# Folding the attention-output, merge and MLP hand-off counts onto fewer semaphores

A Trainium2 kernel in raw Bass, reviewed for correctness before it was run.

## The reference

~~~python
import jax, jax.numpy as jnp
from jax import lax
import numpy as np
D_MODEL = 1024
BATCH = 1
SEQ = 512
DEPTH = 1
A_HEADS = 8
A_HEAD_DIM = 64
A_WIDTH = A_HEADS * A_HEAD_DIM
Q_LORA_RANK = 256
IDX_HEADS = 4
IDX_DIM = 64
TOPK_MAX = 256
Q_BLOCK = 128
B_WIDTH = 512
B_EXPAND = 128
B_HEADS = B_WIDTH // B_EXPAND
B_HEAD_V = B_WIDTH // B_HEADS
CHUNK = 16
D_FF = 4 * D_MODEL
EPS = 1e-6
COL_SIZES = (Q_LORA_RANK, A_WIDTH, A_WIDTH, IDX_DIM, IDX_HEADS,
             B_WIDTH, B_WIDTH, B_WIDTH, B_WIDTH, D_MODEL, D_MODEL)
D_IN = sum(COL_SIZES)
kernel_name = 'hybrid_dsa_hgrn2_gated_block'
def rms_norm(x, g):
    xf = x.astype(jnp.float32)
    y = xf * lax.rsqrt(jnp.mean(xf * xf, axis=-1, keepdims=True) + EPS)
    return (y * g.astype(jnp.float32)).astype(x.dtype)
def split_cols(t, sizes):
    points, acc = [], 0
    for s in sizes[:-1]:
        acc += s
        points.append(acc)
    return jnp.split(t, points, axis=-1)
def dsa_attention(q, k, v, q_idx, k_idx, w_idx):
    B, L = q.shape[0], q.shape[1]
    topk = min(TOPK_MAX, L // 4)
    nblk = L // Q_BLOCK
    key_pos = jnp.arange(L)
    scale = A_HEAD_DIM ** -0.5
    idx_scale = (IDX_DIM ** -0.5) * (IDX_HEADS ** -0.5)
    k_idx_f = k_idx.astype(jnp.float32)
    def to_blocks(t):
        return t.reshape((B, nblk, Q_BLOCK) + t.shape[2:]).swapaxes(0, 1)
    def block(args):
        qb, qib, wb, start = args
        q_pos = start + jnp.arange(Q_BLOCK)
        causal = key_pos[None, :] <= q_pos[:, None]
        rel = jax.nn.relu(jnp.einsum('bthd,bsd->bths', qib.astype(jnp.float32), k_idx_f))
        score = jnp.einsum('bth,bths->bts', wb.astype(jnp.float32) * idx_scale, rel)
        score = jnp.where(causal[None], score, -jnp.inf)
        top_val, top_idx = lax.top_k(score, topk)
        valid = top_val > -jnp.inf
        kg = jax.vmap(lambda kb, ib: kb[ib])(k, top_idx)
        vg = jax.vmap(lambda vb, ib: vb[ib])(v, top_idx)
        logits = jnp.einsum('bthd,btkhd->bhtk', qb.astype(jnp.float32), kg.astype(jnp.float32)) * scale
        logits = jnp.where(valid[:, None], logits, -jnp.inf)
        p = jax.nn.softmax(logits, axis=-1)
        o = jnp.einsum('bhtk,btkhd->bthd', p, vg.astype(jnp.float32))
        return o.astype(q.dtype)
    starts = jnp.arange(nblk) * Q_BLOCK
    out = lax.map(block, (to_blocks(q), to_blocks(q_idx), to_blocks(w_idx), starts))
    return out.swapaxes(0, 1).reshape(B, L, A_WIDTH)
def hgrn2_chunkwise(q, f_logit, i, lb):
    B, L, H, dk = q.shape
    dv = i.shape[-1]
    n = L // CHUNK
    lbh = lb.reshape(H, dk).astype(jnp.float32)
    f = lbh + (1.0 - lbh) * jax.nn.sigmoid(f_logit.astype(jnp.float32))
    k = 1.0 - f
    log_f = jnp.log(f)
    def chunks(t):
        return t.reshape(B, n, CHUNK, H, t.shape[-1])
    qc, kc, vc, gc = chunks(q.astype(jnp.float32)), chunks(k), chunks(i.astype(jnp.float32)), chunks(log_f)
    b = jnp.cumsum(gc, axis=2)
    b_end = b[:, :, -1]
    causal = jnp.tril(jnp.ones((CHUNK, CHUNK), dtype=bool))
    diff = b[:, :, :, None] - b[:, :, None, :]
    decay = jnp.exp(jnp.where(causal[None, None, :, :, None, None], diff, -jnp.inf))
    attn = jnp.einsum('bnthd,bnshd,bntshd->bnhts', qc, kc, decay)
    o_intra = jnp.einsum('bnhts,bnshv->bnthv', attn, vc)
    kv = jnp.einsum('bnshd,bnshv->bnhdv', kc * jnp.exp(b_end[:, :, None] - b), vc)
    def step(S, inp):
        dec, upd = inp
        return dec[..., None] * S + upd, S
    S0 = jnp.zeros((B, H, dk, dv), jnp.float32)
    _, S_prev = lax.scan(step, S0, (jnp.exp(b_end).swapaxes(0, 1), kv.swapaxes(0, 1)))
    S_prev = S_prev.swapaxes(0, 1)
    o_inter = jnp.einsum('bnthd,bnhdv->bnthv', qc * jnp.exp(b), S_prev)
    return (o_intra + o_inter).reshape(B, L, H, dv)
def setup_inputs(seed: int = 0) -> dict:
    key = jax.random.key(seed)
    ks = jax.random.split(key, 24)
    f32 = jnp.float32
    def nrm(k, shape, fan_in):
        return jax.random.normal(k, shape, f32) * (fan_in ** -0.5)
    def gain(k, shape):
        return 1.0 + 0.05 * jax.random.normal(k, shape, f32)
    def bias(k, shape, s=0.01):
        return s * jax.random.normal(k, shape, f32)
    return {
        'x': jax.random.normal(ks[0], (BATCH, SEQ, D_MODEL), f32),
        'c': jax.random.normal(ks[1], (BATCH, D_MODEL), f32),
        'w_ada': nrm(ks[2], (DEPTH, D_MODEL, 6 * D_MODEL), D_MODEL),
        'b_ada': bias(ks[3], (DEPTH, 6 * D_MODEL), 0.02),
        'norm1_g': gain(ks[4], (DEPTH, D_MODEL)),
        'w_in': nrm(ks[5], (DEPTH, D_MODEL, D_IN), D_MODEL),
        'q_lat_norm_g': gain(ks[6], (DEPTH, Q_LORA_RANK)),
        'w_uq': nrm(ks[7], (DEPTH, Q_LORA_RANK, A_WIDTH), Q_LORA_RANK),
        'w_uq_idx': nrm(ks[8], (DEPTH, Q_LORA_RANK, IDX_HEADS * IDX_DIM), Q_LORA_RANK),
        'q_norm_g': gain(ks[9], (DEPTH, A_HEAD_DIM)),
        'k_norm_g': gain(ks[10], (DEPTH, A_HEAD_DIM)),
        'k_idx_norm_g': gain(ks[11], (DEPTH, IDX_DIM)),
        'hgrn_lb': 0.5 * jax.random.normal(ks[12], (DEPTH + 1, B_WIDTH), f32),
        'hgrn_o_norm_g': gain(ks[13], (DEPTH, B_WIDTH)),
        'w_proj_a': nrm(ks[14], (DEPTH, A_WIDTH, D_MODEL), A_WIDTH),
        'w_proj_b': nrm(ks[15], (DEPTH, B_WIDTH, D_MODEL), B_WIDTH),
        'w_out': nrm(ks[16], (DEPTH, D_MODEL, D_MODEL), D_MODEL),
        'norm2_g': gain(ks[17], (DEPTH, D_MODEL)),
        'w_mlp1': nrm(ks[18], (DEPTH, D_MODEL, D_FF), D_MODEL),
        'b_mlp1': bias(ks[19], (DEPTH, D_FF)),
        'w_mlp2': nrm(ks[20], (DEPTH, D_FF, D_MODEL), D_FF),
        'b_mlp2': bias(ks[21], (DEPTH, D_MODEL)),
    }
def reference(x, c, w_ada, b_ada, norm1_g, w_in, q_lat_norm_g, w_uq, w_uq_idx, q_norm_g, k_norm_g,
              k_idx_norm_g, hgrn_lb, hgrn_o_norm_g, w_proj_a, w_proj_b, w_out, norm2_g,
              w_mlp1, b_mlp1, w_mlp2, b_mlp2):
    B, L = x.shape[0], x.shape[1]
    lb_all = jnp.cumsum(jax.nn.softmax(hgrn_lb.astype(jnp.float32), axis=0), axis=0)
    c_act = jax.nn.silu(c)
    for l in range(DEPTH):
        mod = c_act @ w_ada[l] + b_ada[l]
        shift1, scale1, gate1, shift2, scale2, gate2 = jnp.split(mod, 6, axis=-1)
        h = rms_norm(x, norm1_g[l]) * (1.0 + scale1[:, None]) + shift1[:, None]
        proj = h @ w_in[l]
        (q_lat, a_k, a_v, k_idx, w_idx, b_q, b_f, b_i, b_g, gate_a, gate_b) = split_cols(proj, COL_SIZES)
        q_lat = rms_norm(q_lat, q_lat_norm_g[l])
        a_q = rms_norm((q_lat @ w_uq[l]).reshape(B, L, A_HEADS, A_HEAD_DIM), q_norm_g[l])
        a_k = rms_norm(a_k.reshape(B, L, A_HEADS, A_HEAD_DIM), k_norm_g[l])
        a_v = a_v.reshape(B, L, A_HEADS, A_HEAD_DIM)
        q_idx = (q_lat @ w_uq_idx[l]).reshape(B, L, IDX_HEADS, IDX_DIM)
        k_idx = rms_norm(k_idx, k_idx_norm_g[l])
        out_a = dsa_attention(a_q, a_k, a_v, q_idx, k_idx, w_idx)
        hq = jax.nn.silu(b_q).reshape(B, L, B_HEADS, B_EXPAND)
        hf = b_f.reshape(B, L, B_HEADS, B_EXPAND)
        hi = b_i.reshape(B, L, B_HEADS, B_HEAD_V)
        o_b = hgrn2_chunkwise(hq, hf, hi, lb_all[l]).astype(x.dtype)
        o_b = rms_norm(o_b, hgrn_o_norm_g[l].reshape(B_HEADS, B_HEAD_V)).reshape(B, L, B_WIDTH)
        out_b = o_b * jax.nn.silu(b_g)
        merged = jax.nn.sigmoid(gate_a) * (out_a @ w_proj_a[l]) + jax.nn.sigmoid(gate_b) * (out_b @ w_proj_b[l])
        x = x + gate1[:, None] * (merged @ w_out[l])
        h2 = rms_norm(x, norm2_g[l]) * (1.0 + scale2[:, None]) + shift2[:, None]
        y = jnp.square(jax.nn.relu(h2 @ w_mlp1[l] + b_mlp1[l])) @ w_mlp2[l] + b_mlp2[l]
        x = x + gate2[:, None] * y
    return x
_drawn_inputs = setup_inputs
def setup_inputs(seed=0):
    import zlib
    import numpy as np
    out = dict(_drawn_inputs(seed))
    spreads = {}
    factors = {'norm1_g': 3.087,
     'q_lat_norm_g': 7.025,
     'q_norm_g': 8.0,
     'k_norm_g': 8.0,
     'k_idx_norm_g': 7.707,
     'hgrn_lb': 5.504,
     'hgrn_o_norm_g': 4.594,
     'b_mlp1': 25.038,
     'b_mlp2': 199.248,
     'norm2_g': 4.742}
    for name, (base, spread) in spreads.items():
        noise = np.random.default_rng([zlib.crc32(name.encode()), seed]).standard_normal(out[name].shape)
        drawn = base * np.exp(spread * noise) if base else spread * noise
        out[name] = __import__('jax').numpy.asarray(drawn.astype(out[name].dtype))
    for name, factor in factors.items():
        out[name] = (out[name] * factor).astype(out[name].dtype)
    return out
~~~

## The kernel before

This version passed the check below.

Parts that the change does not touch are left out, as marked.

~~~python
from contextlib import ExitStack
import concourse.bass as bass
from concourse import mybir
F32 = mybir.dt.float32
F32R = mybir.dt.float32r
I8 = mybir.dt.int8
ALU = mybir.AluOpType
ACT = mybir.ActivationFunctionType
P = 128
WS = 4
EPS = 1e-6
MASKED = -3.0e38
TAKEN = -3.4028235e38
TAKEN_BELOW = -3.3e38
FORBID = -1.0e30
def hybrid_block(nc, x, c, w_ada, b_ada, norm1_g, w_in, q_lat_norm_g, w_uq, w_uq_idx, q_norm_g,
                 k_norm_g, k_idx_norm_g, hgrn_lb, hgrn_o_norm_g, w_proj_a, w_proj_b, w_out,
                 norm2_g, w_mlp1, b_mlp1, w_mlp2, b_mlp2, out):
    T, D = x.shape[1], x.shape[2]
    KC = D // P
    TB = T // P
    R = q_lat_norm_g.shape[1]
    AW = w_proj_a.shape[1]
    HD = q_norm_g.shape[1]
    AH = AW // HD
    IH = w_uq_idx.shape[2] // HD
    BW = w_proj_b.shape[1]
    BH = BW // P
    DFF = w_mlp1.shape[2]
    TOPK = min(256, T // 4)
    RC, AC, MH = R // P, AW // P, DFF // P // 2
    assert (KC, TB, RC, AC, BH, IH, TOPK) == (8, 4, 2, 4, 4, 4, P) and 2 * HD == P and MH == 16
    C_QLAT = 0
    C_K = C_QLAT + R
    C_V = C_K + AW
    C_KIDX = C_V + AW
    C_WIDX = C_KIDX + HD
    C_B = C_WIDX + IH
    C_GA = C_B + 4 * BW
    C_GB = C_GA + D
    V_C, V_G1, V_G2, V_QG = 0, 8, 16, 24
    V_B1 = 26
    V_B2 = V_B1 + 2 * MH
    V_BADA = V_B2 + KC
    V_LB = V_BADA + 6 * KC
    V_OG = V_LB + 2 * BH
    V_HQ = V_OG + BH
    V_HK = V_HQ + 1
    assert V_HK == P - 1
    U_KIDX, U_WIDX, U_K, U_UQI, U_V, U_UQ, U_B = 2, 3, 4, 8, 9, 13, 14
    U_M = U_B + 16
    U_O = U_M + 3 * KC
    U_1 = [U_O + KC, U_O + KC + 2 * MH]
    U_2 = [u + MH for u in U_1]
    N_UNITS = U_2[1] + MH
    groups = [1] * N_UNITS
    groups[U_UQI], groups[U_UQ] = 2, 4
    for m in range(KC):
        groups[U_M + 3 * m + 2] = 2
    G = [0]
    for g in groups:
        G.append(G[-1] + g)
    E_O = G[U_M]
    E_1 = [E_O + KC, E_O + 2 * KC + MH]
    E_2 = [e + MH for e in E_1]
    w_in_v = w_in[0].rearrange("(k p) n -> p k n", p=P)
    w_uq_v = w_uq[0].rearrange("(k p) (m n) -> p k m n", p=P, n=P)
    w_uqi_v = w_uq_idx[0].rearrange("(k p) (m n) -> p k m n", p=P, n=P)
    w_pa_v = w_proj_a[0].rearrange("(k p) n -> p k n", p=P)
    w_pb_v = w_proj_b[0].rearrange("(k p) n -> p k n", p=P)
    w_out_v = w_out[0].rearrange("(k p) n -> p k n", p=P)
    w_1_v = w_mlp1[0].rearrange("(k p) n -> p k n", p=P)
    w_2_v = w_mlp2[0].rearrange("(k p) n -> p k n", p=P)
    w_ada_v = w_ada[0].rearrange("(k p) (g n) -> g k p n", p=P, g=3)
    out_v = out[0].rearrange("(b p) (m n) -> m p b n", p=P, n=P)
    with ExitStack() as ctx:
        base = -(-nc.sbuf_base // 32) * 32
        KB = 1024
        at = {}
        def place(name, offset, shape, dt=F32):
            at[name] = nc.alloc_sbuf_tensor_at(name, shape, dt, offset=base + offset)
            return at[name]
        w_raw = place("w_raw", 0, [P, WS, 8, P])
        w_hi = place("w_hi", 16 * KB, [P, WS, 8, P], F32R)
# ... lines 85 to 88 left out
        RB = 96 * KB
        bT = place("bT", RB, [P, 4 * BH, T])
        ada_raw = place("ada_raw", RB, [P, 4, 2048])
        rt_k = place("rt_k", RB, [P, 4, T])
        vT = place("vT", RB + 16 * KB, [P, AC, T])
        ob_hi = place("ob_hi", RB, [P, BH, T], F32R)
        ob_lo = place("ob_lo", RB + 8 * KB, [P, BH, T], F32R)
        u_hi = place("u_hi", RB, [P, MH, T], F32R)
        RA = 128 * KB
        kT = place("kT", RA, [P, AC, T])
        qT = place("qT", RA + 8 * KB, [P, AC, T])
        score = place("score", RA + 16 * KB, [P, TB, T])
        v_nat = place("v_nat", RA + 24 * KB, [P, TB, T])
        i_nat = place("i_nat", RA + 32 * KB, [P, TB, T])
        ada_acc = place("ada_acc", RA, [P, 2048])
        x_nat = place("x_nat", RA + 24 * KB, [P, TB, D])
        oa_hi = place("oa_hi", RA + 8 * KB, [P, AC, T], F32R)
        oa_lo = place("oa_lo", RA, [P, AC, T], F32R)
        sig_a = place("sig_a", RA + 16 * KB, [P, 2, T])
        sig_b = place("sig_b", RA + 20 * KB, [P, 2, T])
        ada_acc2 = place("ada_acc2", RA + 24 * KB, [P, 2, 2048])
        u_lo = place("u_lo", RA, [P, MH, T], F32R)
        RL = 168 * KB
        latT = place("latT", RL, [P, RC, T])
        lat_hi = place("lat_hi", RL + 4 * KB, [P, RC, T], F32R)
        lat_lo = place("lat_lo", RL + 8 * KB, [P, RC, T], F32R)
        kiT = place("kiT", RL + 12 * KB, [P, T])
        wiT = place("wiT", RL + 14 * KB, [P, T])
        qiT = place("qiT", RL + 16 * KB, [P, RC, T])
        sq = place("sq", RL + 20 * KB, [P, 2, T])
        rt = place("rt", RL + 24 * KB, [P, 2, T])
# ... lines 120 to 138 left out
        RC_ = 200 * KB
# ... lines 140 to 153 left out
        EPSC = sc[:, 33:34]
        LBD = sc[:, 34:38]
        A2 = sc[:, 40:48]
        SHIFT1, SCALE1, GATE1, SHIFT2, SCALE2, GATE2 = (mod[:, 8 * i:8 * i + 8] for i in range(6))
        bank = [ctx.enter_context(nc.psum_tensor(f"bank{i}", [P, T], F32)) for i in range(8)]
        def sem(name):
            return ctx.enter_context(nc.semaphore(name))
# ... lines 161 to 170 left out
        ada_used, mod_turned, mod_ready = sem("ada_used"), sem("mod_turned"), sem("mod_ready")
        t_ready, t_hi, t_lo = sem("t_ready"), sem("t_hi"), sem("t_lo")
        group_done, lin_evac = sem("group_done"), sem("lin_evac")
        wi_turned, wi_ready = sem("wi_turned"), sem("wi_ready")
        qk_normed = sem("qk_normed")
        score_done, rel_ready, rel_used = sem("score_done"), sem("rel_ready"), sem("rel_used")
        v_turned, v_ready = sem("v_turned"), sem("v_ready")
        i_turned, i_ready = sem("i_turned"), sem("i_ready")
        hg_sig, hg_gated = sem("hg_sig"), sem("hg_gated")
        lvl_ready, lvl_done, lvl_taken = sem("lvl_ready"), sem("lvl_done"), sem("lvl_taken")
        ks_ready, ks_turned, kn_ready, kv_done, s_ready, o_done = (
            sem("ks_ready"), sem("ks_turned"), sem("kn_ready"), sem("kv_done"), sem("s_ready"),
            sem("o_done"))
        osq_ready, osq_summed, ort_ready, o_ready, obhi_ready, ob_ready = (
            sem("osq_ready"), sem("osq_summed"), sem("ort_ready"), sem("o_ready"), sem("obhi_ready"),
            sem("ob_ready"))
        logit_done, logit_masked, nmax_ready, exp_done, prob_ready = (
            sem("logit_done"), sem("logit_masked"), sem("nmax_ready"), sem("exp_done"),
            sem("prob_ready"))
        prob_turned, probT_ready, pv_done, oahi_ready, oa_ready = (
            sem("prob_turned"), sem("probT_ready"), sem("pv_done"), sem("oahi_ready"), sem("oa_ready"))
        gates_ready, merged_ready = sem("gates_ready"), sem("merged_ready")
        u_hi_ready, u_ready = sem("u_hi_ready"), sem("u_ready")
        y_turned, out_staged = sem("y_turned"), sem("out_staged")
        out_written = [sem("out_written0"), sem("out_written1")]
        block = ctx.enter_context(nc.Block())
        ds = bass.ds
        OFF_Q = [P * b * (b + 1) // 2 for b in range(TB)]
        OFF_K = [0, 512, 896, 1152]
        @block.sync
        def _(sp):
            for k in range(TB):
                sp.dma_start(x_nat[:, k], x[0, k * P:(k + 1) * P, :]).then_inc(x_loaded, 16)
            for k in range(KC):
                if k >= 4:
                    sp.wait_ge(ada_used, k - 3)
                sp.dma_start(ada_raw[:, k % 4], w_ada_v[0, k]).then_inc(ada_loaded[k % 4], 16)
            def load(n, slot, halves):
                if not isinstance(n, int) or n >= WS:
                    sp.wait_ge(lo_ready, n - WS + 1)
                for dst, src in halves:
# ... lines 212 to 218 left out
            load(3, 3, columns(w_in_v, 3, ds(C_WIDX, P)))
            for j in range(AC):
                n = U_K + j
                load(n, n % WS, columns(w_in_v, n % WS, ds(C_K + j * P, P)))
            s = U_UQI % WS
            load(U_UQI, s, [(w_raw[:, s, 4 * k:4 * k + 2], w_uqi_v[:, k]) for k in range(RC)])
            for j in range(AC):
                n = U_V + j
                load(n, n % WS, columns(w_in_v, n % WS, ds(C_V + j * P, P)))
            s = U_UQ % WS
            load(U_UQ, s, [(w_raw[:, s, 4 * k:4 * k + 4], w_uq_v[:, k]) for k in range(RC)])
            with sp.Fori(0, 4) as i:
                for j in range(4):
# ... lines 232 to 244 left out
            with sp.Fori(0, 2) as i:
                for j in range(4):
                    s = (U_O + j) % WS
                    load(4 * i + (U_O + j), s, columns(w_out_v, s, ds(((4 * i + j) * P), P)))
            for half in range(2):
                with sp.Fori(0, 4) as i:
                    for j in range(4):
                        s = (U_1[half] + j) % WS
                        load(4 * i + (U_1[half] + j), s,
                             columns(w_1_v, s, ds(((4 * i + (MH * half + j)) * P), P)))
                with sp.Fori(0, 4) as i:
                    for j in range(4):
                        s = (U_2[half] + j) % WS
                        load(4 * i + (U_2[half] + j), s,
                             columns(w_2_v, s, ds(((2 * i + j // 2) * P), P), MH * half + 8 * (j % 2)))
            for m in range(KC):
                sp.wait_ge(out_staged, m + 1)
# ... lines 262 to 265 left out
        def _(pool):
# ... lines 267 to 283 left out
            for l in range(7):
                H = 1 << l
# ... lines 286 to 295 left out
            def split_lo(n, s):
                pool.wait_ge(hi_ready, n + 1)
                nc.gpsimd.tensor_tensor(w_lo[:, s], w_raw[:, s], w_hi[:, s].bitcast(F32),
                                        ALU.subtract).then_inc(lo_ready, 1)
            with pool.Fori(0, N_UNITS // WS) as i:
                for s in range(WS):
# ... lines 302 to 305 left out
        def _(act):
# ... lines 307 to 379 left out
            take(5, kT[:, 1]); split_hi(9)
            act.wait_ge(t_lo, KC)
            root(2, 10, rt[:, 0], HD)
            act.wait_ge(wi_turned, 1)
# ... lines 384 to 389 left out
            act.wait_ge(lin_evac, 8)
            for j in range(AC):
                square(kT[:, j])
                if j >= 1:
                    root(2 + j, 10 + j, rt_k[:, j - 1], HD)
            root(2 + AC, 10 + AC, rt_k[:, AC - 1], HD)
            nrel = [0]
            def relus(qb):
# ... lines 398 to 412 left out
            take(13, vT[:, 3]); split_hi(16)
            for j in range(AC):
                take(14 + j, qT[:, j])
            split_hi(17)
            for sb in range(TB):
                act.wait_ge(v_turned, sb + 1)
                nc.scalar.activation(v_nat[:, sb], bank[2 + sb][:], ACT.Copy).then_inc(v_ready, 1)
            act.wait_ge(rt_used, 1 + AC)
            def b_blocks(part):
                with act.Fori(0, 2) as i:
# ... lines 423 to 430 left out
            b_blocks(0)
            for j in range(AC):
                square(qT[:, j])
                if j >= 1:
                    root(6 + j, 14 + j, rt_q[:, j - 1], HD)
            root(6 + AC, 14 + AC, rt_q[:, AC - 1], HD)
            b_blocks(1)
            act.wait_ge(lin_evac, G[U_M])
            for sb in range(TB):
                act.wait_ge(i_turned, sb + 1)
                nc.scalar.activation(i_nat[:, sb], bank[2 + sb][:], ACT.Copy).then_inc(i_ready, 1)
            act.wait_ge(rt_used, 1 + 2 * AC)
            for h in range(BH):
                if h >= 1:
# ... lines 445 to 475 left out
                        nc.scalar.activation(prT[:, OFF_K[kb]:OFF_K[kb] + w], bank[2 + kb][:, kb * P:T],
                                             ACT.Copy).then_inc(probT_ready, 1)
                    if (h - 1) % 2 == 1:
                        j = (h - 1) // 2
                        act.wait_ge(pv_done, h)
                        nc.scalar.activation(oa_hi[:, j], bank[j % 2][:], ACT.Copy).then_inc(oahi_ready, 1)
            act.wait_ge(ob_ready, BH)
            with act.Fori(0, 2) as i:
                for m in range(4):
                    for j in range(2):
                        src = w_ada_v[ds(i + 1, 1), 2 * m + j].rearrange("o p n -> p (o n)")
                        act.wait_ge(ada_used, 8 * i + (8 + 2 * m + j - 1))
                        act.dma_start(ada_raw[:, 2 + j], src).then_inc(ada_loaded[2 + j], 16)
                    for j in range(3):
                        n = U_M + 3 * m + j
                        act.wait_ge(group_done, 16 * i + G[n + 1])
                        if j < 2:
                            if j == 0:
                                act.wait_ge(merged_ready, 4 * i + max(m - 1, 0))
                            dst = (sig_a, sig_b)[j]
                            nc.scalar.activation(dst[:, m % 2], bank[4 * (m % 2) + j][:],
                                                 ACT.Sigmoid).then_inc(gates_ready, 1)
                        n4 = n + WS
                        act.wait_ge(w_loaded[n4 % WS], 96 * i + 32 * (n4 // WS + 1))
                        split_hi(None, n4 % WS)
            for m in range(KC):
                act.wait_ge(lin_evac, E_O + m + 1)
                square(xT[:, m], sq_o)
                split_hi(U_O + m + WS)
            root(11, 26, rt_o[:], D)
            for k in range(KC):
                act.wait_ge(t_ready, KC + RC + k + 1)
                nc.scalar.activation(h_hi[:, k], tmp[:, k % 2], ACT.Identity,
                                     bias=SHIFT2[:, k:k + 1]).then_inc(t_hi, 1)
            for half in range(2):
                with act.Fori(0, 4) as i:
                    for j in range(4):
                        n = U_1[half] + j
                        act.wait_ge(group_done, 4 * i + G[n + 1])
                        act.wait_ge(u_ready, 4 * i + max(MH * half + j - 1, 0))
                        nc.scalar.activation(relu_u[:, j % 2], bank[G[n] % 2][:], ACT.Relu,
                                             bias=col[:, ds(4 * i + (V_B1 + MH * half + j), 1)]
                                             ).then_inc(lin_evac, 1)
                        act.wait_ge(lin_evac, 4 * i + (E_1[half] + j + 1))
                        nc.scalar.activation(u_hi[:, ds(4 * i + j, 1)].rearrange("p o t -> p (o t)"),
                                             relu_u[:, j % 2], ACT.Square).then_inc(u_hi_ready, 1)
                        act.wait_ge(w_loaded[n % WS], 32 * i + 32 * (n // WS + 2))
                        split_hi(None, n % WS)
                with act.Fori(0, 3 if half else 4) as i:
                    for j in range(4):
                        n = U_2[half] + j
                        act.wait_ge(group_done, 4 * i + G[n + 1])
                        act.wait_ge(w_loaded[n % WS], 32 * i + 32 * (n // WS + 2))
                        split_hi(None, n % WS)
            for m in range(KC):
                act.wait_ge(y_turned, m + 1)
                if m >= 2:
                    act.wait_ge(out_written[m % 2], 16 * (m // 2))
# ... lines 534 to 536 left out
        def _(dve):
# ... lines 538 to 546 left out
            dve.wait_ge(vec_loaded, 16 * 15)
            step(v.tensor_tensor(LBD, col[:, V_LB:V_LB + BH], col[:, V_LB + BH:V_LB + 2 * BH], ALU.max))
            v.tensor_tensor(LBC, col[:, V_LB:V_LB + BH], LBD, ALU.subtract)
            v.tensor_tensor(OML, col[:, V_LB + BH:V_LB + 2 * BH], LBD, ALU.subtract).then_inc(lb_ready, 1)
            def ada_sum(acc, k, slot, loaded):
                dve.wait_ge(ada_loaded[slot], loaded)
                if k == 0:
                    v.tensor_scalar(acc, ada_raw[:, slot], CA[:, 0:1], None, ALU.mult).then_inc(ada_used, 1)
                else:
                    v.scalar_tensor_tensor(out=acc, in0=ada_raw[:, slot], scalar=CA[:, k:k + 1], in1=acc,
                                           op0=ALU.mult, op1=ALU.add).then_inc(ada_used, 1)
# ... lines 558 to 571 left out
            def scaled(src, g, rr):
                s = nt[0]
                nt[0] += 1
                if s >= 2:
                    dve.wait_ge(t_lo, s - 1)
                v.scalar_tensor_tensor(out=tmp[:, s % 2], in0=src, scalar=g, in1=rr, op0=ALU.mult,
                                       op1=ALU.mult).then_inc(t_ready, 1)
                return s
            def lows(s, shift, hi, lo):
                dve.wait_ge(t_hi, s + 1)
                if shift is None:
                    v.tensor_tensor(lo, tmp[:, s % 2], hi.bitcast(F32), ALU.subtract).then_inc(t_lo, 1)
                else:
                    v.scalar_tensor_tensor(out=lo, in0=tmp[:, s % 2], scalar=shift, in1=hi.bitcast(F32),
                                           op0=ALU.add, op1=ALU.subtract).then_inc(t_lo, 1)
            def norm_split(src, gains, rr, shifts, hi, lo, n):
                prev = None
                for k in range(n + 1):
                    if k < n:
                        s = scaled(src[:, k], gains[:, k:k + 1], rr)
                    if prev is not None:
                        kk = k - 1
                        lows(prev, None if shifts is None else shifts[:, kk:kk + 1], hi[:, kk], lo[:, kk])
                    prev = s
            norm_split(xT, A1, rt[:, 0], SHIFT1, h_hi, h_lo, KC)
            dve.wait_ge(rt_ready, 2)
            step(v.reciprocal(rt[:, 1], rt[:, 1]))
            norm_split(latT, col[:, V_QG:V_QG + RC], rt[:, 1], None, lat_hi, lat_lo, RC)
            def head_norm(j, dst, g, rr):
                dve.wait_ge(rt_ready, j + 1)
# ... lines 602 to 604 left out
            head_norm(2, kiT[:], KIG, rt[:, 0])
            for j in range(AC):
                head_norm(3 + j, kT[:, j], col[:, V_HK:V_HK + 1], rt_k[:, j])
            dve.wait_ge(wi_ready, 1)
            s = 0
            for qb in range(1, TB):
                n = (qb + 1) * P
                for h in range(IH):
                    dve.wait_ge(rel_ready, s + 1)
                    w = wi_nat[:, qb, h:h + 1]
                    if h == 0:
                        v.tensor_scalar(score[:, qb, 0:n], rel[:, s % 2, 0:n], w, None,
                                        ALU.mult).then_inc(rel_used, 1)
                    else:
                        dve.wait_ge(rel_used, s)
                        v.scalar_tensor_tensor(out=score[:, qb, 0:n], in0=rel[:, s % 2, 0:n], scalar=w,
# ... lines 621 to 628 left out
            for i in range(TOPK // 8):
                for r in range(2):
                    for qb in range(1, TB):
                        n = (qb + 1) * P
                        dve.wait_ge(dve_own, base_own + 6 * i + 3 * r + qb - 3)
                        if r == 0:
                            v.max(top8[:, qb - 1], score[:, qb, 0:n]).then_inc(dve_own, 1)
                        else:
                            v.match_replace(score[:, qb, 0:n], top8[:, qb - 1], score[:, qb, 0:n],
                                            TAKEN).then_inc(dve_own, 1)
# ... lines 639 to 644 left out
            step(v.tensor_scalar(score[:, 0, 0:P], causal[:], 0.0, FORBID, ALU.is_lt, ALU.mult))
            for j in range(AC):
                head_norm(7 + j, qT[:, j], col[:, V_HQ:V_HQ + 1], rt_q[:, j])
            dve.wait_ge(rt_used, 1 + 2 * AC)
            nl = [0]
            for h in range(BH):
# ... lines 651 to 667 left out
                def taken(l):
# ... lines 669 to 671 left out
                    if l < 0:
                        v.tensor_tensor(dst, src, ident[:].unsqueeze(1).to_broadcast([P, TB, P]),
                                        ALU.mult).then_inc(lvl_taken, 1)
                    else:
                        dve.wait_ge(lvl_taken, 8 * h + l + 1)
                        v.copy_predicated(dst, lvl_mask[:, l].unsqueeze(1).to_broadcast([P, TB, P]),
                                          src).then_inc(lvl_taken, 1)
                for l in range(7):
                    H = 1 << l
# ... lines 681 to 698 left out
                for b in range(TB - 1):
                    dve.wait_ge(kv_done, (TB - 1) * (h + 1))
                    kv = bank[4][:, b * P:(b + 1) * P]
                    if b == 0:
                        v.tensor_copy(hg_s[:, 0], kv).then_inc(s_ready, 1)
                    else:
                        dve.wait_ge(s_ready, (TB - 1) * h + b)
                        v.scalar_tensor_tensor(out=hg_s[:, b], in0=hg_s[:, b - 1],
# ... lines 707 to 714 left out
                v.tensor_tensor(ob_lo[:, h], hg_t[:], ob_hi[:, h].bitcast(F32),
                                ALU.subtract).then_inc(ob_ready, 1)
            for h in range(AH + 1):
                if h < AH:
                    for qb in range(TB):
                        i = TB * h + qb
                        n = (qb + 1) * P
                        dve.wait_ge(logit_done, i + 1)
                        if h >= 2 and qb == 0:
                            dve.wait_ge(prob_turned, TB * (h - 1))
                        v.tensor_tensor_reduce(
                            out=pr[:, h % 2, OFF_Q[qb]:OFF_Q[qb] + n], in0=bank[6 + i % 2][:, 0:n],
                            in1=score[:, qb, 0:n], scale=1.0, scalar=TAKEN, op0=ALU.add, op1=ALU.max,
                            accum_out=smx[:, 0, h, qb:qb + 1]).then_inc(logit_masked, 1)
                    dve.wait_ge(logit_masked, TB * (h + 1))
                    v.tensor_scalar(smx[:, 1, h], smx[:, 0, h], -(HD ** -0.5), None,
                                    ALU.mult).then_inc(nmax_ready, 1)
                if h >= 2 and h % 2 == 0:
                    j = h // 2 - 1
                    dve.wait_ge(oahi_ready, j + 1)
                    v.tensor_tensor(oa_lo[:, j], bank[j % 2][:], oa_hi[:, j].bitcast(F32),
                                    ALU.subtract).then_inc(oa_ready, 1)
                if h < AH:
                    dve.wait_ge(exp_done, TB * (h + 1))
                    step(v.reciprocal(smx[:, 2, h], smx[:, 2, h]))
                    for qb in range(TB):
                        p = pr[:, h % 2, OFF_Q[qb]:OFF_Q[qb] + (qb + 1) * P]
                        v.tensor_scalar(p, p, smx[:, 2, h, qb:qb + 1], None,
                                        ALU.mult).then_inc(prob_ready, 1)
            with dve.Fori(0, 2) as i:
                for m in range(4):
                    for j in range(2):
                        k = 2 * m + j
                        dve.wait_ge(ada_loaded[2 + j], 64 * i + (32 + 16 * (m + 1)))
                        dve.wait_ge(ada_used, 8 * i + (8 + k))
                        acc = ada_acc2[:, ds(i, 1)].rearrange("p o n -> p (o n)")
                        if k == 0:
                            v.tensor_scalar(acc, ada_raw[:, 2 + j], CA[:, 0:1], None,
                                            ALU.mult).then_inc(ada_used, 1)
                        else:
                            v.scalar_tensor_tensor(out=acc, in0=ada_raw[:, 2 + j], scalar=CA[:, k:k + 1],
                                                   in1=acc, op0=ALU.mult, op1=ALU.add).then_inc(ada_used, 1)
                    dve.wait_ge(gates_ready, 8 * i + (2 * m + 2))
                    dve.wait_ge(group_done, 16 * i + G[U_M + 3 * m + 3])
                    b = 4 * (m % 2)
# ... lines 760 to 772 left out
                    v.tensor_tensor(ml, sig_a[:, m % 2], mh.bitcast(F32),
                                    ALU.subtract).then_inc(merged_ready, 1)
            own[0] += 32
            dve.wait_ge(ada_used, 24)
# ... lines 777 to 785 left out
                v.scalar_tensor_tensor(out=xT[:, m], in0=bank[g % 2][:], scalar=GATE1[:, m:m + 1],
                                       in1=xT[:, m], op0=ALU.mult, op1=ALU.add).then_inc(lin_evac, 1)
            dve.wait_ge(rt_ready, 12)
            step(v.reciprocal(rt_o[:], rt_o[:]))
            norm_split(xT, A2, rt_o[:], SHIFT2, h_hi, h_lo, KC)
            dve.wait_ge(t_lo, 2 * KC + RC)
            for half in range(2):
                with dve.Fori(0, 4) as i:
                    for j in range(4):
                        own0 = own[0] + j
                        dve.wait_ge(lin_evac, 4 * i + (E_1[half] + j + 1))
                        v.tensor_tensor(sqr_u[:, j % 2], relu_u[:, j % 2], relu_u[:, j % 2],
                                        ALU.mult).then_inc(dve_own, 1)
                        dve.wait_ge(dve_own, 4 * i + (own0 + 1))
                        dve.wait_ge(u_hi_ready, 4 * i + (16 * half + j + 1))
                        v.tensor_tensor(u_lo[:, ds(4 * i + j, 1)].rearrange("p o t -> p (o t)"),
                                        sqr_u[:, j % 2],
                                        u_hi[:, ds(4 * i + j, 1)].rearrange("p o t -> p (o t)").bitcast(F32),
                                        ALU.subtract).then_inc(u_ready, 1)
                own[0] += 16
                for m in range(KC):
                    dve.wait_ge(group_done, G[U_2[half]] + 2 * m + 2)
                    if half == 0:
                        step(v.tensor_scalar(sqr_u[:, m % 2], bank[m % 2][:],
                                             col[:, V_B2 + m:V_B2 + m + 1], GATE2[:, m:m + 1], ALU.add,
                                             ALU.mult))
                        v.tensor_tensor(xT[:, m], xT[:, m], sqr_u[:, m % 2], ALU.add).then_inc(lin_evac, 1)
                    else:
                        dve.wait_ge(lin_evac, E_2[0] + KC)
                        v.scalar_tensor_tensor(out=xT[:, m], in0=bank[m % 2][:], scalar=GATE2[:, m:m + 1],
                                               in1=xT[:, m], op0=ALU.mult, op1=ALU.add).then_inc(lin_evac, 1)
        @block.tensor
        def _(pe):
            mm = nc.tensor.matmul
            def product(slot, b, rhs_hi, rhs_lo, js, first=True, last=True, before=None):
                n = len(js)
                for i, j in enumerate(js):
# ... lines 823 to 868 left out
            pe.wait_ge(mod_ready, 1)
            unit(0, before=lambda k: pe.wait_ge(t_lo, k + 1))
            for n in (1, 2, 3, 4):
                unit(n)
            sum_squares(1, RC, ones)
            unit(5)
            sum_squares(2, 1, twins)
# ... lines 876 to 881 left out
            pe.wait_ge(lo_ready, U_UQI + 1)
            pe.wait_ge(t_lo, KC + RC)
            for m in range(2):
                g = G[U_UQI] + m
                pe.wait_ge(lin_evac, g - 1)
                product(U_UQI % WS, g % 2, h_rhs(lat_hi), h_rhs(lat_lo), [4 * k + m for k in range(RC)])
            for j in range(AC):
                sum_squares(3 + j, 1, twins)
            nscore = [0]
# ... lines 891 to 916 left out
            for sb in range(TB):
                for j in range(AC):
                    end = nc.tensor.transpose(bank[2 + sb][:, j * P:(j + 1) * P], vT[:, j, sb * P:(sb + 1) * P],
                                              ident[:])
# ... lines 921 to 929 left out
            b_blocks(0)
            for j in range(AC):
                sum_squares(7 + j, 1, twins)
            b_blocks(1)
# ... lines 934 to 942 left out
            for h in range(BH):
                q = bT[:, h]
                for l in range(-1, 7):
# ... lines 946 to 950 left out
                    for b in range(TB):
                        t = slice(b * P, (b + 1) * P)
                        lhs, rhs = (hg_k[:, t], q[:, t]) if l < 0 else (hg_qk[:, l % 2, t], hg_qk[:, l % 2, t])
                        end = mm(bank[2 + (l + 1) % 2][:, t], lhs, rhs, start=True, stop=True)
                    end.then_inc(lvl_done, 1)
# ... lines 956 to 984 left out
            pe.wait_ge(ob_ready, BH)
            pe.wait_ge(rt_used, 1 + 2 * AC)
            for h in range(AH + 1):
                if h < AH:
# ... lines 989 to 996 left out
                if h >= 1:
                    g = h - 1
                    r = HD * (g % 2)
                    j = g // 2
                    for kb in range(TB):
                        if g:
                            pe.wait_ge(probT_ready, TB * (g - 1) + kb + 1)
                        for qb in range(kb, TB):
                            pe.wait_ge(prob_ready, TB * g + qb + 1)
                            o = OFF_Q[qb] + kb * P
                            end = nc.tensor.transpose(bank[2 + kb][:, qb * P:(qb + 1) * P],
                                                      pr[:, g % 2, o:o + P], ident[:])
                        end.then_inc(prob_turned, 1)
                    if j >= 2:
                        pe.wait_ge(oa_ready, j - 1)
                    for kb in range(TB):
                        pe.wait_ge(probT_ready, TB * g + kb + 1)
                        w = T - kb * P
                        end = mm(bank[j % 2][r:r + HD, kb * P:T], v_nat[:, kb, g * HD:(g + 1) * HD],
                                 prT[:, OFF_K[kb]:OFF_K[kb] + w], start=kb == 0, stop=kb == TB - 1)
                    end.then_inc(pv_done, 1)
            pe.wait_ge(oa_ready, AC)
            with pe.Fori(0, 2) as i:
                for m in range(4):
                    b = 4 * (m % 2)
                    n = U_M + 3 * m
                    pe.wait_ge(merged_ready, 4 * i + max(m - 1, 0))
                    pe.wait_ge(lo_ready, 12 * i + (n + 1))
                    product(n % WS, b, h_rhs(h_hi), h_rhs(h_lo), range(KC))
                    pe.wait_ge(lo_ready, 12 * i + (n + 2))
                    product((n + 1) % WS, b + 1, h_rhs(h_hi), h_rhs(h_lo), range(KC))
                    pe.wait_ge(lo_ready, 12 * i + (n + 3))
                    product((n + 2) % WS, b + 2, h_rhs(oa_hi), h_rhs(oa_lo), range(0, 4))
                    product((n + 2) % WS, b + 3, h_rhs(ob_hi), h_rhs(ob_lo), range(4, 8))
            pe.wait_ge(merged_ready, KC)
            pe.wait_ge(ada_used, 24)
            for j in range(4 * KC):
                end = mm(bank[2][:, j:j + 1], ada_acc2[:, j // 16, (j % 16) * P:(j % 16 + 1) * P],
                         ones[:, 0:1], start=True, stop=True)
            end.then_inc(mod_turned, 1)
            for m in range(KC):
                n = U_O + m
                g = G[n]
                pe.wait_ge(lin_evac, E_O + m - 1)
                pe.wait_ge(lo_ready, n + 1)
                product(n % WS, g % 2, h_rhs(m_hi), h_rhs(m_lo), range(KC))
                if m:
                    sum_square(11, m == 1, False, ones, sq_o)
            sum_square(11, False, True, ones, sq_o)
            pe.wait_ge(t_lo, KC + RC + KC)
            for half in range(2):
                pe.wait_ge(lin_evac, E_1[half])
                with pe.Fori(0, 4) as i:
                    for j in range(4):
                        n = U_1[half] + j
                        g = G[n]
                        pe.wait_ge(lo_ready, 4 * i + (n + 1))
                        pe.wait_ge(lin_evac, 4 * i + (E_1[half] + j - 1))
                        product(n % WS, g % 2, h_rhs(h_hi), h_rhs(h_lo), range(KC))
                pe.wait_ge(u_ready, 16 * (half + 1))
                def down(i, js=range(4)):
                    for j in js:
                        n = U_2[half] + j
                        pe.wait_ge(lo_ready, 4 * i + (n + 1))
                        if j % 2 == 0:
                            pe.wait_ge(lin_evac, 2 * i + (E_2[half] + j // 2 - 1))
                        off = 8 * (j % 2)
                        product(n % WS, j // 2, lambda k, o=off: u_hi[:, o + k], lambda k, o=off: u_lo[:, o + k],
                                range(8), first=j % 2 == 0, last=j % 2 == 1)
                with pe.Fori(0, 4) as i:
                    down(i)
            for m in range(KC):
                pe.wait_ge(lin_evac, E_2[1] + m + 1)
                if m >= 2:
                    pe.wait_ge(out_staged, m - 1)
                for b in range(TB):
                    end = nc.tensor.transpose(bank[2 + m % 2][:, b * P:(b + 1) * P],
                                              xT[:, m, b * P:(b + 1) * P], ident[:])
                end.then_inc(y_turned, 1)
_INS = ['x', 'c', 'w_ada', 'b_ada', 'norm1_g', 'w_in', 'q_lat_norm_g', 'w_uq', 'w_uq_idx', 'q_norm_g',
        'k_norm_g', 'k_idx_norm_g', 'hgrn_lb', 'hgrn_o_norm_g', 'w_proj_a', 'w_proj_b', 'w_out',
        'norm2_g', 'w_mlp1', 'b_mlp1', 'w_mlp2', 'b_mlp2']
def kernel(**inputs):
# ... lines 1080 to 1084 left out
    for name in _INS:
        a = np.ascontiguousarray(inputs[name])
        arrays[f"in_{name}"] = a
        args.append(nc.dram_tensor(f"in_{name}", a.shape, mybir.dt.from_np(a.dtype),
                                   kind="ExternalInput").ap())
    out = nc.dram_tensor("out", inputs["x"].shape, F32, kind="ExternalOutput").ap()
# ... lines 1091 to 1093 left out
~~~

## The change

The change removes the semaphore `u_ready` and lets the MLP's low-part writes continue the count of `t_lo`, which stands at `T_U = 2 * KC + RC` when the MLP starts. It also lets the last two attention low-part writes count on `merged_ready` ahead of the eight merge trips, so that `oa_ready` serves only the first two head pairs. All increments on each shared semaphore come from the vector engine in program order. The waits are shifted by the new base counts, and the separate wait for the attention output before the merge loop goes away.

~~~diff
--- before.py
+++ after.py
@@ -62,8 +62,9 @@
         G.append(G[-1] + g)
     E_O = G[U_M]
     E_1 = [E_O + KC, E_O + 2 * KC + MH]
     E_2 = [e + MH for e in E_1]
+    T_U = 2 * KC + RC
     w_in_v = w_in[0].rearrange("(k p) n -> p k n", p=P)
     w_uq_v = w_uq[0].rearrange("(k p) (m n) -> p k m n", p=P, n=P)
     w_uqi_v = w_uq_idx[0].rearrange("(k p) (m n) -> p k m n", p=P, n=P)
     w_pa_v = w_proj_a[0].rearrange("(k p) n -> p k n", p=P)
@@ -188,10 +189,11 @@
             sem("logit_done"), sem("logit_masked"), sem("nmax_ready"), sem("exp_done"),
             sem("prob_ready"))
         prob_turned, probT_ready, pv_done, oahi_ready, oa_ready = (
             sem("prob_turned"), sem("probT_ready"), sem("pv_done"), sem("oahi_ready"), sem("oa_ready"))
-        gates_ready, merged_ready = sem("gates_ready"), sem("merged_ready")
-        u_hi_ready, u_ready = sem("u_hi_ready"), sem("u_ready")
+        gates_ready = sem("gates_ready")
+        merged_ready = sem("merged_ready")
+        u_hi_ready = sem("u_hi_ready")
         y_turned, out_staged = sem("y_turned"), sem("out_staged")
         out_written = [sem("out_written0"), sem("out_written1")]
         block = ctx.enter_context(nc.Block())
         ds = bass.ds
@@ -490,9 +492,9 @@
                         n = U_M + 3 * m + j
                         act.wait_ge(group_done, 16 * i + G[n + 1])
                         if j < 2:
                             if j == 0:
-                                act.wait_ge(merged_ready, 4 * i + max(m - 1, 0))
+                                act.wait_ge(merged_ready, 4 * i + (m + 1))
                             dst = (sig_a, sig_b)[j]
                             nc.scalar.activation(dst[:, m % 2], bank[4 * (m % 2) + j][:],
                                                  ACT.Sigmoid).then_inc(gates_ready, 1)
                         n4 = n + WS
@@ -511,9 +513,9 @@
                 with act.Fori(0, 4) as i:
                     for j in range(4):
                         n = U_1[half] + j
                         act.wait_ge(group_done, 4 * i + G[n + 1])
-                        act.wait_ge(u_ready, 4 * i + max(MH * half + j - 1, 0))
+                        act.wait_ge(t_lo, 4 * i + (T_U + MH * half + j - 1))
                         nc.scalar.activation(relu_u[:, j % 2], bank[G[n] % 2][:], ACT.Relu,
                                              bias=col[:, ds(4 * i + (V_B1 + MH * half + j), 1)]
                                              ).then_inc(lin_evac, 1)
                         act.wait_ge(lin_evac, 4 * i + (E_1[half] + j + 1))
@@ -732,9 +734,9 @@
                 if h >= 2 and h % 2 == 0:
                     j = h // 2 - 1
                     dve.wait_ge(oahi_ready, j + 1)
                     v.tensor_tensor(oa_lo[:, j], bank[j % 2][:], oa_hi[:, j].bitcast(F32),
-                                    ALU.subtract).then_inc(oa_ready, 1)
+                                    ALU.subtract).then_inc(oa_ready if j < 2 else merged_ready, 1)
                 if h < AH:
                     dve.wait_ge(exp_done, TB * (h + 1))
                     step(v.reciprocal(smx[:, 2, h], smx[:, 2, h]))
                     for qb in range(TB):
@@ -800,9 +802,9 @@
                         dve.wait_ge(u_hi_ready, 4 * i + (16 * half + j + 1))
                         v.tensor_tensor(u_lo[:, ds(4 * i + j, 1)].rearrange("p o t -> p (o t)"),
                                         sqr_u[:, j % 2],
                                         u_hi[:, ds(4 * i + j, 1)].rearrange("p o t -> p (o t)").bitcast(F32),
-                                        ALU.subtract).then_inc(u_ready, 1)
+                                        ALU.subtract).then_inc(t_lo, 1)
                 own[0] += 16
                 for m in range(KC):
                     dve.wait_ge(group_done, G[U_2[half]] + 2 * m + 2)
                     if half == 0:
@@ -1014,22 +1016,21 @@
                         w = T - kb * P
                         end = mm(bank[j % 2][r:r + HD, kb * P:T], v_nat[:, kb, g * HD:(g + 1) * HD],
                                  prT[:, OFF_K[kb]:OFF_K[kb] + w], start=kb == 0, stop=kb == TB - 1)
                     end.then_inc(pv_done, 1)
-            pe.wait_ge(oa_ready, AC)
             with pe.Fori(0, 2) as i:
                 for m in range(4):
                     b = 4 * (m % 2)
                     n = U_M + 3 * m
-                    pe.wait_ge(merged_ready, 4 * i + max(m - 1, 0))
+                    pe.wait_ge(merged_ready, 4 * i + (m + 1))
                     pe.wait_ge(lo_ready, 12 * i + (n + 1))
                     product(n % WS, b, h_rhs(h_hi), h_rhs(h_lo), range(KC))
                     pe.wait_ge(lo_ready, 12 * i + (n + 2))
                     product((n + 1) % WS, b + 1, h_rhs(h_hi), h_rhs(h_lo), range(KC))
                     pe.wait_ge(lo_ready, 12 * i + (n + 3))
                     product((n + 2) % WS, b + 2, h_rhs(oa_hi), h_rhs(oa_lo), range(0, 4))
                     product((n + 2) % WS, b + 3, h_rhs(ob_hi), h_rhs(ob_lo), range(4, 8))
-            pe.wait_ge(merged_ready, KC)
+            pe.wait_ge(merged_ready, KC + 2)
             pe.wait_ge(ada_used, 24)
             for j in range(4 * KC):
                 end = mm(bank[2][:, j:j + 1], ada_acc2[:, j // 16, (j % 16) * P:(j % 16 + 1) * P],
                          ones[:, 0:1], start=True, stop=True)
@@ -1042,9 +1043,9 @@
                 product(n % WS, g % 2, h_rhs(m_hi), h_rhs(m_lo), range(KC))
                 if m:
                     sum_square(11, m == 1, False, ones, sq_o)
             sum_square(11, False, True, ones, sq_o)
-            pe.wait_ge(t_lo, KC + RC + KC)
+            pe.wait_ge(t_lo, T_U)
             for half in range(2):
                 pe.wait_ge(lin_evac, E_1[half])
                 with pe.Fori(0, 4) as i:
                     for j in range(4):
@@ -1052,9 +1053,9 @@
                         g = G[n]
                         pe.wait_ge(lo_ready, 4 * i + (n + 1))
                         pe.wait_ge(lin_evac, 4 * i + (E_1[half] + j - 1))
                         product(n % WS, g % 2, h_rhs(h_hi), h_rhs(h_lo), range(KC))
-                pe.wait_ge(u_ready, 16 * (half + 1))
+                pe.wait_ge(t_lo, T_U + MH * (half + 1))
                 def down(i, js=range(4)):
                     for j in js:
                         n = U_2[half] + j
                         pe.wait_ge(lo_ready, 4 * i + (n + 1))
~~~

## The check

The check is the build for the chip, then a run in the instruction-level simulator with its race detector on. The run must end, and the outputs must be finite and agree with the reference within bounds. The ways it can end:

A. it passes
B. a data race: two accesses to the same memory (SBUF, PSUM or DRAM) that nothing orders, a PSUM bank conflict among them
C. a semaphore race: a wait that different increments can meet, or an increment or clear that is not ordered with a wait and can change what the wait sees
D. deadlock or hang: instructions wait on each other for ever, whether the build finds the cycle, the simulator stops, or the run times out
E. NaN or inf turns up in an output or on the way
F. wrong values: finite, but they differ from the reference by more than the check allows
G. a read of memory that was never written or still holds another tile's data, or an access out of bounds
H. the build refuses the kernel: no space, an operand or instruction that the hardware rules do not allow, or a check of the builder such as low-precision accumulation
I. the chip stops the program with an error

## The review, before the run

**Merge loop, first trip: the riskiest place.** `oa_lo[:, j]` is written on DVE for j = 0..3, at h = 2, 4, 6, 8. After the change, j = 0 and 1 raise `oa_ready` to 2, and j = 2 and 3 raise `merged_ready` to 1 and then 2. The merge trips t = 0..7 then raise it to 3..10.

The old PE code had `pe.wait_ge(oa_ready, AC)` in front of the loop, so all four pairs were finished. That line is gone. Its replacement is `pe.wait_ge(merged_ready, 4 * i + (m + 1))`.

- At i = 0, m = 0 the wait is for 1, which only proves `oa_lo[:, 2]`.
- The old term `max(m - 1, 0)` plus the base of 2 would be 2 here. Dropping the `max` made it 1.
- At m = 1 the wait is 2, which covers j = 3, but one trip too late.

Trip 0 uses these things of pair j = 3:

- `product((n + 1) % WS, b + 1, ...)` writes bank 1. ACT reads `bank[j % 2]` = bank 1 for `oa_hi[:, 3]`, and DVE reads it for `oa_lo[:, 3]`.
- `product((n + 2) % WS, b + 2, h_rhs(oa_hi), h_rhs(oa_lo), range(0, 4))` reads `oa_hi[:, 3]` and `oa_lo[:, 3]`.

Both writers start only after the last `pv_done`, which PE raises immediately before this loop. At that moment `merged_ready` is already 1 from the h = 6 pass, so PE does not stop.

The other waits in trip 0 are `lo_ready` at U_M+1, U_M+2 and U_M+3. The merge loop itself splits only n + WS, from U_M+4 on. Units U_M..U_M+3 were therefore split before it; the lookahead of four (`take(13...)` then `split_hi(16)`) puts that in `b_blocks`, before attention. These waits carry no order from `oa_hi[:, 3]` or `oa_lo[:, 3]`.

The first product into bank 0 takes a while, so the bytes may well be right in time. Nothing orders the accesses, however. The Trainium skill's PSUM page says that accesses of two engines to one bank and quadrant must be guarded by a semaphore.

**Rest of the merge loop.** With base 2, trip t waits for t + 1, which is t - 1 merges. Banks `4 * (m % 2)` were last used by trip t - 2, so t >= 1 is covered. Trip 4 waits for 5, which is three merges, and that is enough. ACT's identical wait protects `sig_a` and `sig_b` with the same numbers. `sig_a` and `sig_b` lie over `score`, whose last reads precede the exponentials that ACT already waited for. After the loop, `KC + 2` = 10 is the true total.

**Bank 0, 2 and 3 in trip 0.** Bank 0 is free once `merged_ready` is 1. Banks 2 and 3 were evacuated by ACT, and PE waited for `probT_ready`.

**oa_ready.** PE waits for j - 1 = 1 and 2 at j = 2 and 3. Both increments still arrive, so there is no hang.

**t_lo.** The norms give 8 + 2 + 8 = 18 = `T_U`. ACT waits for `4 * i + (T_U + MH * half + j - 1)`: 17, 18, 19 and so on. Unit k needs k - 1 finished low parts before `relu_u[:, j % 2]` is reused, and the wait gives exactly that. The first value, 17, is reached before PE can produce the group. PE waits for 34 and 50, which match 18 + 16 and 18 + 32. Earlier waits on `t_lo` ask for at most 18 and keep their meaning.

**Semaphore ownership.** Every visible increment of `t_lo` and `merged_ready` comes from DVE in order, so no foreign increment meets a wait.

**Hang, shapes, numerics.** No wait exceeds its total. No operand, layout or dtype changes, and the arithmetic is the same.

**Least trust:** PE's wait at i = 0, m = 0, value 1 where 2 is needed.

A 4%, B 87%, C 4%, D 2%, E 0.5%, F 1.5%, G 0.5%, H 0.3%, I 0.2%.
Forecast: B

## The result

The version failed with a data race.

~~~text
PsumBankConflict: PSUM bank conflict (core 0): PE WRITE(bank1) and the earlier DVE READ(bank1) both use PSUM bank 1, partitions 0-31, and nothing orders them: the earlier instruction is DVE instruction #489 and engine PE is only synchronized with DVE instructions through #488. Two engines may not access one 2048-byte PSUM bank within the same 32-partition quadrant at the same time, reads included and whether or not their bytes overlap (here partitions 0-127 on DVE and 0-127 on PE): the bank is one single-ported RAM per partition and the hardware does not arbitrate. On trn2 the NEFF runs to completion and NRT reports TRAINIUM_NC_ERROR_TYPE_PSUM_COLLISION (NRT_EXEC_COMPLETED_WITH_ERR, code 1004), a colliding read can return corrupted data and a colliding Activation or DVE write is mostly dropped; measured for every pairing of a PE write, an Activation read or write and a DVE read or write in one block, clean across quadrants and across banks. Order the two with a semaphore wait, or put them on different banks. (neuron-cc's scheduler fences such pairs, in a pass concourse does not run; Tile serializes the accesses to each PSUM bank.)
Prior Instruction I-2906 : DVE TensorTensor wait:S[oahi_ready]>=4 out=[dt.float32r@oa_lo_70_set+1536:[[2048, 128], [1, 512]]] in=[dt.float32@bank1_set:[[512, 128], [1, 512]], dt.float32@oa_hi_69_set+1536:[[2048, 128], [1, 512]]] op=AluOpType.subtract  update:S[merged_ready]++1
Current Instruction I-4814 :  PE Matmult wait:S[lo_ready]>=R[PE_tmp_4811] out=[dt.float32@bank1_set:[[512, 128], [1, 512]]] in=[dt.float32r@h_hi_53_set:[[4096, 128], [1, 512]], dt.float32r@w_hi_50_set+3072:[[4096, 128], [1, 128]]] start_tensor_calc=True stop_tensor_calc=False tile_size=(128, 128) tile_position=(0, 0) 
~~~

## The repair

A later version passed the same check. Against the failing version:

~~~diff
--- before.py
+++ after.py
@@ -1011,18 +1011,19 @@
                         end.then_inc(prob_turned, 1)
                     if j >= 2:
                         pe.wait_ge(oa_ready, j - 1)
                     for kb in range(TB):
                         pe.wait_ge(probT_ready, TB * g + kb + 1)
                         w = T - kb * P
                         end = mm(bank[j % 2][r:r + HD, kb * P:T], v_nat[:, kb, g * HD:(g + 1) * HD],
                                  prT[:, OFF_K[kb]:OFF_K[kb] + w], start=kb == 0, stop=kb == TB - 1)
                     end.then_inc(pv_done, 1)
+            pe.wait_ge(merged_ready, 2)
             with pe.Fori(0, 2) as i:
                 for m in range(4):
                     b = 4 * (m % 2)
                     n = U_M + 3 * m
                     pe.wait_ge(merged_ready, 4 * i + (m + 1))
                     pe.wait_ge(lo_ready, 12 * i + (n + 1))
                     product(n % WS, b, h_rhs(h_hi), h_rhs(h_lo), range(KC))
                     pe.wait_ge(lo_ready, 12 * i + (n + 2))
                     product((n + 1) % WS, b + 1, h_rhs(h_hi), h_rhs(h_lo), range(KC))
~~~

## Why

**The fault.** Two edits together remove an ordering. DVE now counts the low parts of the attention output on two semaphores: `ALU.subtract).then_inc(oa_ready if j < 2 else merged_ready, 1)`. On PE the line `pe.wait_ge(oa_ready, AC)` before the merge loop is deleted, and its duty passes to `pe.wait_ge(merged_ready, 4 * i + (m + 1))` inside the loop.

**The arithmetic.** `merged_ready` becomes 1 when `oa_lo[:, 2]` is written (DVE pass h = 6) and 2 when `oa_lo[:, 3]` is written (h = 8). At i = 0, m = 0 the wait asks for 1, so it proves pair 2 and says nothing of pair 3. The old per-trip need was `max(m - 1, 0)`. With a base of 2 that is 2 on the first trip. The new formula equals base + (m - 1), which falls to 1 there because the clamp at zero is gone.

**How the message comes about.**
- The prior instruction waits for `oahi_ready` >= 4, reads bank 1, writes `oa_lo` at element 1536 = 3 × 512, and raises `merged_ready`. That is j = 3.
- The PE instruction writes bank 1 from `h_hi` with `w_hi` at 3072 = 3 × 1024, which is slot 3. `U_M` is 30, so `(n + 1) % WS` is 31 % 4 = 3 at m = 0. At m = 2, the other trip that uses bank 1 here, it is 37 % 4 = 1. So this is the second product at m = 0. It must be i = 0, since by i = 1 PE has already waited for more than 2.
- Its own wait is on `lo_ready`, which concerns weights.
- PE is synchronized "through #488" and the read is #489. At h = 8 DVE skips both `if h < AH` blocks, so `oa_lo[:, 3]` directly follows the last `prob_ready` scaling of h = 7. PE did wait for that scaling before its last transposes. The order falls one instruction short.

PE raises the last `pv_done`, and only then can ACT fill `oa_hi[:, 3]` and DVE subtract. Meanwhile PE runs on into the loop. The same gap leaves ACT's read of bank 1 and the third product's reads of `oa_hi[:, 3]` and `oa_lo[:, 3]` unordered. The tool names only the bank conflict. Whether it would have reported the others is not run.

**The repair.** One line, `pe.wait_ge(merged_ready, 2)`, stands before `with pe.Fori(0, 2) as i:`. The second increment is attached to the very DVE instruction the message names. That instruction had waited for ACT's fourth `oahi_ready`, so ACT's bank read and the `oa_hi[:, 3]` write are ordered too. No merge trip can raise the semaphore earlier, because the merges follow on DVE in program order. This is a cure: it restores what `pe.wait_ge(oa_ready, AC)` gave, and the later version passed. Restoring the old line itself would hang now, as `oa_ready` ends at 2 (not run).

**Not involved.** The repair leaves alone the move of `u_ready` onto `t_lo` with `T_U`, the wait for `KC + 2`, the split declarations, and ACT's wait for `4 * i + (m + 1)`. On its first trip ACT needs no pair-3 data.

**Not settled.** No output of the failing version is shown, so whether its numbers would have been right in the simulator is unknown.

## On a chip

It could: the Trainium skill's PSUM page says the hardware does not arbitrate between engines on one bank and quadrant, that a collision ends the run with status 1004 and that colliding reads mostly return wrong data. Whether the two accesses would really meet in time is not shown, since PE first fills bank 0 before it writes bank 1; if they met, `oa_lo[:, 3]` could be corrupted.

## The review in hindsight

The forecast was right, and for the right reason. The deciding step was to put the number into the new wait for the first trip ("the wait is for 1, which only proves `oa_lo[:, 2]`") and then to ask what trip 0 touches of pair 3. That named bank 1 and the product that writes it, `product((n + 1) % WS, b + 1, ...)`, which is the pair of accesses in the tool's message.

It also asked whether another wait closed the gap by accident, and dismissed the `lo_ready` waits because the splits they count come before attention. That argument places the splits of U_M to U_M+3 in `b_blocks`, whose body is left out, so it was an inference from the lookahead of four seen in `take(13, vT[:, 3]); split_hi(16)`. The message agrees with it: the matmul waits on `lo_ready` and is still unordered with the DVE read.

Its remark that the bytes may be in time did not lead it to A, because it judged by ordering and not by likely timing.

## What to carry to other kernels

When one semaphore takes over another's count, work out every wait afresh for the first trip, and name which producer each value proves finished. A formula such as `max(m - 1, 0)` shifted by a base and stripped of its clamp, base + (m - 1), asks for one less than the base on the first trip: check whether that trip needs the whole base. When a full wait before a loop is deleted, list everything the first trip touches, PSUM banks included, and find for each the wait that now covers its last earlier user.
